# A change to a kernel

A Trainium2 kernel in raw Bass. Each change is traced through the code before it is run; then its result is given, and at the end why.

## The inputs

From the reference program:

~~~python
D_MODEL = 1024
BATCH = 1
SEQ = 1024
DEPTH = 1
CTX_LEN = 256
GRID_W = 64
MIX_WIDTH = D_MODEL
HY_WIDTH = MIX_WIDTH // 2
HG_WIDTH = MIX_WIDTH - HY_WIDTH
HG_HEADS = 4
HG_HEAD_DIM = HG_WIDTH // HG_HEADS
HY_ORDER = 2
HY_SHORT = 3
HY_BANDS = 16
HY_POS_DIM = 2 * HY_BANDS + 1
HY_FILTER_HIDDEN = 64
HY_DECAY_TARGET = 1e-2
HY_FAST_DECAY = 0.3
HY_SLOW_DECAY = 1.5
HY_WINDOW_SHIFT = 0.05
CHUNK = 64
N_EXPERTS = 16
CAPACITY_FACTOR = 2
EXPERT_FF = 2 * D_MODEL
IN_COLS = 3 * HY_WIDTH + 5 * HG_WIDTH
EPS = 1e-6
DEPTH_2 = 2
MIX_W = D_MODEL
FOURIER_W = MIX_W // 4
FOURIER_GROUPS = 4
FOURIER_GD = FOURIER_W // FOURIER_GROUPS
POOL_W = MIX_W // 4
POOL_WINDOWS = (2, 4, 8, 16)
POOL_GD = POOL_W // len(POOL_WINDOWS)
ATTN_W = MIX_W - FOURIER_W - POOL_W
QK_DIM = 64
V_DIM = 2 * QK_DIM
N_HEADS = ATTN_W // V_DIM
QK_W = N_HEADS * 2 * QK_DIM
Q_BLOCK = 128
ROPE_THETA = 10000.0
A_OFF = 0
B_OFF = A_OFF + FOURIER_W
Q_OFF = B_OFF + POOL_W
K_OFF = Q_OFF + QK_W
def setup_inputs(seed=0):
    out = dict(first_inputs(seed))
    for name, value in second_inputs(seed + 1).items():
        if name != "x":
            out[name + "_2"] = value
    return out
def setup_inputs(seed=0):
    import zlib
    import numpy as np
    out = dict(_drawn_inputs(seed))
    spreads = {}
    factors = {'ctx': 8.0,
     'c_ctx': 8.0,
     'hy_conv_b': 5.138,
     'hy_pos_b1': 3.801,
     'hy_freq1': 8.0,
     'hy_pos_b2': 3.218,
     'hy_freq2': 8.0,
     'hy_norm_g': 5.101,
     'hg_lb': 5.534,
     'hg_norm_g': 7.145,
     'norm2_g': 4.88,
     'ctx_2': 2.706,
     'norm_g_2': 4.217,
     'qk_norm_g_2': 8.0,
     'lam_vecs_2': 8.0,
     'subln_g_2': 7.177}
    for name, (base, spread) in spreads.items():
        noise = np.random.default_rng([zlib.crc32(name.encode()), seed]).standard_normal(out[name].shape)
        drawn = base * np.exp(spread * noise) if base else spread * noise
        out[name] = jnp.asarray(drawn.astype(out[name].dtype))
    for name, factor in factors.items():
        out[name] = (out[name] * factor).astype(out[name].dtype)
    return out
~~~

## The kernel

This version passes the check below. Parts that the changes do not touch are left out, as marked.

~~~python
import math
from contextlib import ExitStack, contextmanager
import concourse.bass as bass
import numpy as np
from concourse import mybir
F32 = mybir.dt.float32
F32R = mybir.dt.float32r
BF16 = mybir.dt.bfloat16
U32 = mybir.dt.uint32
ALU = mybir.AluOpType
ACT = mybir.ActivationFunctionType
AX = mybir.AxisListType.X
P = 128
D = 1024
KD = D // P
SEQ = 1024
NT = SEQ // P
CTX = 256
NC_ = CTX // P
TOK = SEQ + CTX
BANK = 512
GRID = 64
EPS = 1e-6
HY = 512
# ... lines 25 to 28 left out
E = 16
# ... lines 30 to 38 left out
QK = 64
QUARTER = SEQ // 4
# ... lines 41 to 44 left out
        self.sem, self.n = sem, 0
# ... lines 46 to 51 left out
        self.sem, self.base = sem, 0
    def at(self, k):
        return self.base + 16 * k
# ... lines 55 to 58 left out
        self.nc, self.io, self.tap = nc, io, tap
# ... lines 60 to 64 left out
        self.load = [Lane(self.sem(f"load_done_{i}")) for i in range(12)]
        self.store = [Lane(self.sem(f"store_done_{i}")) for i in range(8)]
        self.hstore = [Lane(self.sem(f"store_done_hw_{i}")) for i in range(8)]
    def sem(self, name):
        return self.stack.enter_context(self.nc.semaphore(name))
    def stored(self, eng, lanes):
        for lane in lanes:
            eng.wait_ge(lane.sem, lane.at(0))
    def dram(self, name, shape, dt=F32):
        kind = "ExternalOutput" if self.tap and name in self.tap else "Internal"
        return self.nc.dram_tensor(name, shape, dt, kind=kind).ap()
    def keep(self, name, shape, dt=F32):
        return self.stack.enter_context(self.nc.sbuf_tensor(name, shape, dt))
class Stage:
    def __init__(self, core, name):
        self.core, self.nc, self.name = core, core.nc, name
# ... lines 81 to 85 left out
    def sb(self, name, shape, dt=F32):
        return self.stack.enter_context(self.nc.sbuf_tensor(f"{self.name}_{name}", shape, dt))
# ... lines 88 to 90 left out
    def sem(self, name):
        core = self.core
        s = core.zeroed_sems.pop() if core.zeroed_sems else core.sem(f"stage_{core.n_stage_sems}_{self.name}_{name}")
        core.n_stage_sems += 1
        core.used_sems.append(s)
        return s
# ... lines 97 to 100 left out
        core = self.core
        mine, core.used_sems = core.used_sems, []
# ... lines 103 to 117 left out
        self.high, self.low = st.sb(name + "_high", shape, F32R), st.sb(name + "_low", shape, F32R)
# ... lines 119 to 125 left out
    at, n = {}, 0
    for name, k in vec:
        at[name] = n
        n += k
    return at, n
AT_A, N_A = offsets(VEC_A)
# ... lines 132 to 152 left out
        bank = st.banks(8)
        vecs, columns, silu_done, mods_done = (st.sem(x) for x in ("vecs", "columns", "silu", "mods"))
        cols_copied, w_used, bias_added = (st.sem(x) for x in ("cols_copied", "w_used", "bias_added"))
        high, low = st.sem("high"), st.sem("low")
# ... lines 157 to 274 left out
        self.core, self.nc = core, core.nc
# ... lines 276 to 279 left out
        self.acc = [[t[:, v * BANK:(v + 1) * BANK] for v in range(2)] for t in whole]
# ... lines 281 to 284 left out
        (self.half_used, self.summed, self.finished, self.biased, self.copied, self.picks, self.biases) = (
            st.sem(k) for k in ("vec_half_used", "vec_summed", "vec_finished", "vec_biased", "vec_copied", "vec_picks", "vec_biases"))
# ... lines 287 to 293 left out
        j, half = divmod(h, 2)
# ... lines 295 to 297 left out
        kind, g = self.jobs[j]
# ... lines 299 to 303 left out
        for to, g in self.bias_of:
# ... lines 305 to 307 left out
        kind, _ = self.jobs[j]
# ... lines 309 to 330 left out
        kind, _ = self.jobs[j]
# ... lines 332 to 352 left out
        core, c0 = self.core, 4 * self.COLS[0]
# ... lines 354 to 370 left out
    def copy(self, act, j):
        r = j - self.NC
        act.wait_ge(self.finished, j + 1)
        self.reuse_row(act, r)
        self.nc.scalar.activation(self.rows[r % 2], self.row_bank[r % 2][0:2, :], ACT.Copy).then_inc(self.copied, 1)
    def store(self, sp, j):
        r = j - self.NC
        kind, g = self.jobs[j]
# ... lines 379 to 394 left out
        self.core, self.nc = core, core.nc
        self.N = len(LATE) - LATE_MID
        self.raw = [t.rearrange("p (k n) -> p k n", n=BANK) for t in x]
        self.acc = [[t[:, v * BANK:(v + 1) * BANK] for v in range(2)] for t in whole]
        self.rows = [t[0:2, 0:BANK] for t in spent]
        self.bank = banks
        self.high, self.low = ([t[:, 4 * v:4 * v + 4, :].rearrange("p h t -> p (h t)") for v in range(2)] for t in staged)
# ... lines 402 to 404 left out
        self.picks, self.used, self.summed, self.highs, self.lows, self.finished, self.copied = (
            st.sem("next_" + k) for k in ("picks", "used", "summed", "highs", "lows", "finished", "copied"))
# ... lines 407 to 453 left out
        to = self.bank[j % 2][0:2, :]
# ... lines 455 to 460 left out
    def copy(self, act, j):
        act.wait_ge(self.finished, j + 1)
        if j >= 2:
            act.wait_ge(self.kept[j % 2], 16 * (j // 2))
        else:
            act.wait_ge(self.core.store[j].sem, self.core.store[j].at(NT // 2))
        self.nc.scalar.activation(self.rows[j % 2], self.bank[j % 2][0:2, :], ACT.Copy).then_inc(self.copied, 1)
# ... lines 468 to 476 left out
        self.core, self.nc = core, core.nc
# ... lines 478 to 512 left out
    def keep(self, sp):
        sp.wait_ge(self.sines, 2)
        sp.dma_start(self.core.hy_wave, self.wave).then_inc(self.kept, 16)
class LateMods:
    RING, ROWS, N = 2, 2, LATE_MID
    def __init__(self, core, st, rows):
        self.core, self.nc = core, core.nc
        self.raw = [st.sb(f"raw{i}", [P, KD, BANK]) for i in range(self.RING)]
        self.rows = rows
        self.bank = st.banks(2)
        self.done, self.copied = (core.sem(f"late_{k}") for k in ("product", "rows_copied"))
        self.lane, self.kept = core.load[9:9 + self.RING], core.hstore[0:self.ROWS]
# ... lines 525 to 538 left out
    def copy(self, act, j):
        act.wait_ge(self.done, j + 1)
        if j >= self.ROWS:
            act.wait_ge(self.kept[j % self.ROWS].sem, self.kept[j % self.ROWS].at(j // self.ROWS))
        self.nc.scalar.activation(self.rows[j % self.ROWS][:, :], self.bank[j % 2][0:2, :], ACT.Copy).then_inc(self.copied, 1)
# ... lines 544 to 555 left out
def stage_front(core, name, segs, order, groups, rope=None, space=None, late=None, given=None, follow=False, mod=None,
# ... lines 557 to 565 left out
    N, G = len(jobs), len(groups)
    first, final = {}, {}
    for i, (g, _) in enumerate(jobs):
        first.setdefault(g, i)
        final[g] = i
# ... lines 571 to 574 left out
    R = len(turned_of)
    n_q = sum(1 for i in turned_of if jobs[i][1][4][0] == 0)
    HM = 2 * HEADS2
    units, u = [], 0
# ... lines 579 to 582 left out
    RX, RS, NB, KP = 4, 6, 4, 4
    with Stage(core, name) as st:
# ... lines 585 to 603 left out
        whole = [whole0 if ahead and i == 0 else st.sb(f"whole{i}", [P, KD, P]) for i in range(2)]
        passed = whole[1][:, :, :].rearrange("p k t -> p (k t)") if space else junk
        ss, rms, rstd = st.sb("ss", [P, n]), st.sb("rms", [P, n]), st.sb("rstd", [P, n])
        bank = st.banks(8)
        (rms_done, xn_done, turned, out_a, out_v, split, done, copied_a, copied_v, high, low, w_free) = (
            st.sem(k) for k in ("rms", "xn", "turned", "out_a", "out_v", "split", "product", "copied_a", "copied_v",
                                "high", "low", "w_free"))
        if R:
            gain, heads_rms = st.sb("gain", [P, 2, QK]), st.sb("heads_rms", [P, R, HM])
# ... lines 613 to 661 left out
        with st.block() as block:
# ... lines 663 to 782 left out
                def keep(t):
                    pool.wait_ge(rescaled, t - FIRST + 1)
                    pool.dma_start(core.x2[(t - FIRST) * P:(t - FIRST + 1) * P, :], x2[t % 2]).then_inc(core.store[t % 2].sem, 16)
# ... lines 786 to 1001 left out
            def _(dve):
# ... lines 1003 to 1047 left out
                def total(a):
# ... lines 1049 to 1139 left out
HY_RAW, HY_EARLY = 2, 3
class HyenaStart:
    def __init__(self, core):
        win, wave, w_in, skip = core.filter_in
        rest = win[:, :, :].rearrange("p j c -> p (j c)")
        self.raw = [rest[:, i * SEQ:(i + 1) * SEQ] for i in range(HY_RAW)]
        self.fold = [[rest[:, HY_RAW * SEQ + (2 * i + s) * (SEQ // 2):HY_RAW * SEQ + (2 * i + s + 1) * (SEQ // 2)]
                      for s in range(2)] for i in range(2)]
        self.mix = [wave[:, :]] + [w[:, :, :].rearrange("p s c -> p (s c)") for w in w_in]
# ... lines 1149 to 1154 left out
def load_hyena_raw(core, sp, i):
    raw, lane = hyena_raw(core, i)
    sp.dma_start(raw, core.proj_t[i * P:(i + 1) * P, 0:SEQ]).then_inc(lane.sem, 16)
def short_conv(core, step, i, to):
    w0, b0 = AT_A["hy_conv_w"], AT_A["hy_conv_b"]
    nc, raw = core.nc, hyena_raw(core, i)[0]
    w = [core.col_a[:, w0 + 12 * j + i:w0 + 12 * j + i + 1] for j in range(3)]
    r, m = raw.rearrange("p (r c) -> p r c", c=GRID), to.rearrange("p (r c) -> p r c", c=GRID)
    step(nc.vector.tensor_scalar(to, raw, w[1], core.col_a[:, b0 + i:b0 + i + 1], ALU.mult, ALU.add))
    step(nc.vector.scalar_tensor_tensor(m[:, :, 1:GRID], r[:, :, 0:GRID - 1], w[0], m[:, :, 1:GRID], ALU.mult, ALU.add))
    return nc.vector.scalar_tensor_tensor(m[:, :, 0:GRID - 1], r[:, :, 1:GRID], w[2], m[:, :, 0:GRID - 1], ALU.mult, ALU.add)
def hyena_fold(core, n, tile, natural):
    half = SEQ // 2
    add, sub = core.hyena_start.fold[n % 2]
    lo, hi = tile[:, 1:half], tile[:, SEQ - 1:half:-1] if natural else tile[:, half + 1:SEQ]
    core.nc.gpsimd.tensor_copy(add[:, 0:1], tile[:, half:half + 1])
    core.nc.gpsimd.tensor_copy(sub[:, 0:1], tile[:, 0:1])
    core.nc.gpsimd.tensor_tensor(add[:, 1:half], lo, hi, ALU.add)
    return core.nc.gpsimd.tensor_tensor(sub[:, 1:half], lo, hi, ALU.subtract)
# ... lines 1174 to 1186 stand in the diff
        tab_odd = [st.sb(k, [P, HF, SEQ // 2]) for k in ("cos_odd", "sin_odd")]
        tab_even = [st.sb(k, [P, HF, SEQ // 4]) for k in ("cos_even", "sin_even")]
        wave_high, hs = st.sb("wave_high", [P, SEQ], F32R), st.sb("hs", [P, SEQ], F32R)
        w_fold = st.sb("w_fold", [P, 2, 2, HY])
        w_high, w_low = (st.sb(k, [P, 2, 2, HY], F32R) for k in ("w_high", "w_low"))
        lag0 = st.sb("lag0", [P, 2])
# ... lines 1193 to 1216 stand in the diff
                core.stored(sp, core.hstore[0:6])
                sp.dma_start(lag0[:, :], io["t_lag0"]).then_inc(windows, 16)
                for tab, part, loaded in ((tab_odd, "odd", odd_tables), (tab_even, "even", even_tables)):
                    for i, k in enumerate(("cos", "sin")):
                        sp.dma_start(tab[i][:, :, :], io[f"t_lag_{k}_{part}"].rearrange("(j p) k -> p j k", p=P)).then_inc(loaded, 16)
                n = 0
                for u, (o, g, s) in enumerate(units):
                    for f in (g, g + 2):
# ... lines 1225 to 1237 stand in the diff
                            n += 1
            @block.tensor
            def _(pe):
                def tap(o, t):
                    u, j = o * NT + t, ORDER[t]
                    if u >= 2:
                        pe.wait_ge(windowed, u - 1)
                    for s in range(2):
                        b, x = bank[2 * (u % 2) + s][:, :], hs[:, j * P:(j + 1) * P]
                        nc.tensor.matmul(b, x, w_high[:, o, s, :], start=True, stop=False)
                        last = nc.tensor.matmul(b, x, w_low[:, o, s, :], start=False, stop=True)
# ... lines 1249 to 1255 stand in the diff
                    f = g + 2 * kind
                    return nc.tensor.matmul(bank[spec_bank(q)][:, :], tab_odd[s][:, j, f * P:(f + 1) * P], fold[o][s][:, HF + j, :],
                                            start=(j == 0), stop=(j == HF - 1))
# ... lines 1259 to 1271 stand in the diff
                    else:
                        for i in range(2):
                            j = 2 * (kind - 2) + i
                            last = nc.tensor.matmul(bank[spec_bank(q)][:, :], tab_even[s][:, j, g * P:(g + 1) * P],
                                                    fold[o][s][:, j, :], start=(i == 0), stop=(i == 1))
                    last.then_inc(spec, 1)
                pe.wait_ge(split, 1)
                pe.wait_ge(high, 2)
                pe.wait_ge(wsplit, 1)
                pe.wait_ge(ones_set, 1)
                tap(0, 0)
                tap(0, 1)
                for t in range(NT):
                    if t + 2 < NT:
                        tap(0, t + 2)
                    if t < HF:
                        pe.wait_ge(windowed, t + 1)
                        if t == 0:
                            pe.wait_ge(odd_tables, 32)
                        for q in range(4):
                            last = odd_term(q, t)
# ... lines 1293 to 1314 stand in the diff
                def first_tile(o):
                    u = o * NT + ORDER.index(0)
                    act.wait_ge(taps, u + 1)
                    if o == 0:
                        act.wait_ge(split, 1)
                        act.wait_ge(windows, 16)
                    for s in range(2):
                        last = nc.scalar.activation(first[s], bank[2 * (u % 2) + s][:, :], ACT.Copy, scale=lag0[:, 0:1])
                    last.then_inc(firsts, 1)
                act.wait_ge(core.load[8].sem, core.load[8].at(2))
                nc.scalar.activation(wave_high[HFF:P, :], wave[HFF:P, :], ACT.Copy).then_inc(high, 1)
                nc.scalar.activation(hs[0:HFF, :], wave[0:HFF, :], ACT.Copy).then_inc(high, 1)
# ... lines 1327 to 1368 stand in the diff
                def fold_weights(o):
                    nc.vector.tensor_tensor(w_fold[:, o, 0, :], w_in[o][:, 0, :], w_in[o][:, 1, :], ALU.add)
                    nc.vector.tensor_tensor(w_fold[:, o, 1, :], w_in[o][:, 0, :], w_in[o][:, 1, :], ALU.subtract).then_inc(wfold, 1)
                def split_weights(o):
                    dve.wait_ge(whigh, o + 1)
                    nc.vector.tensor_tensor(w_low[0:HFF, o, :, :], w_fold[0:HFF, o, :, :], w_high[0:HFF, o, :, :].bitcast(F32),
                                            ALU.subtract).then_inc(wsplit, 1)
                def window(o, t):
                    u, j = o * NT + t, ORDER[t]
                    dve.wait_ge(taps, u + 1)
                    a, b = bank[2 * (u % 2)][:, :], bank[2 * (u % 2) + 1][:, :]
                    if j == 0:
                        dve.wait_ge(firsts, o + 1)
                        nc.vector.scalar_tensor_tensor(first[0], b, lag0[:, 1:2], first[0], ALU.mult, ALU.add)
                        step(nc.vector.scalar_tensor_tensor(first[1], a, lag0[:, 1:2], first[1], ALU.mult, ALU.add))
                        a, b = first
                    nc.vector.tensor_tensor(fold[o][0][:, j, :], a, win[:, j, :], ALU.mult)
                    nc.vector.tensor_tensor(fold[o][1][:, j, :], b, win[:, j, :], ALU.mult).then_inc(windowed, 1)
                def size(o, t):
# ... lines 1388 to 1420 stand in the diff
                nc.vector.tensor_tensor(hs[HFF:P, :], wave[HFF:P, :], wave_high[HFF:P, :].bitcast(F32), ALU.subtract).then_inc(split, 1)
                split_weights(0)
# ... lines 1423 to 1430 stand in the diff
                    if t:
                        size(0, t - 1)
# ... lines 1433 to 1455 stand in the diff
            core.load[j].close(len(range(j, HY_EARLY, HY_RAW)))
# ... lines 1457 to 1474 left out
    for to, s in ((r0, d), (c, 1 - d)):
# ... lines 1476 to 1480 left out
    for to, s in ((r0, d), (c, 1 - d)):
# ... lines 1482 to 1486 left out
def hgrn_queries(nc, q, gate, r0, c):
    pairs, gates = [[2, SEQ // 2], [1, 2]], [[2, SEQ // 2], [TOK + 1, 2]]
# ... lines 1489 to 1492 left out
def stage_hyena(core, name="hyena"):
    nc, io = core.nc, core.io
    CH, TH = HY // P, SEQ // 2
    HB, FT, UN = BANK // 2, TH // P, 2 * TH // P
    RAW, RSP = 3, 2
    HELPED = range(CH + 2, 3 * CH)
    with Stage(core, name) as st:
        start = core.hyena_start
        st.sb("started", [P, KD * BANK + 4 * D])
        mix = start.mix + [st.sb(f"mix{i}", [P, SEQ])[:, :] for i in range(HY_EARLY, 3 * CH)]
        forward = st.sb("forward", [P, 8 * SEQ + 16 * HY])
        start.extra = st.sb("raw2", [P, SEQ])[:, :]
        at = [0]
# ... lines 1506 to 1509 left out
        spec = [take(4 * HY).rearrange("p (q c) -> p q c", c=HY) for f in range(RSP)]
# ... lines 1511 to 1517 left out
        copied = start.spare
        sm, df = term[0][0], term[0][1]
        ones = st.sb("ones", [P, P])
        bank = st.banks(8)
# ... lines 1522 to 1548 left out
        with st.block() as block:
# ... lines 1550 to 1569 left out
            def _(pool):
                core.stored(pool, core.hstore[0:6])
                nc.gpsimd.memset(ones[:, :], 1.0).then_inc(ones_set, 1)
                for o in range(2):
# ... lines 1574 to 1581 left out
                    for f in range(FT):
                        F, Q = o * FT + f, o * (FT - 1) + f
# ... lines 1584 to 1606 left out
            def _(act):
# ... lines 1608 to 1629 left out
                def copy_half(n):
                    o, f, s, even, odd = unit(n)
# ... lines 1632 to 1635 left out
                def side_term(i, r):
                    w0, b0 = AT_A["hy_conv_w"], AT_A["hy_conv_b"]
                    if r == 0:
                        lane, count = raw_lane(i)
# ... lines 1640 to 1642 left out
                        nc.scalar.activation(mix[i], hyena_raw(core, i)[0], ACT.Identity,
                                             scale=core.col_a[:, w0 + 12 + i:w0 + 12 + i + 1], bias=core.col_a[:, b0 + i:b0 + i + 1])
# ... lines 1645 to 1647 left out
                    last = nc.scalar.activation(sides(i)[r - 1], raw, ACT.Copy,
                                                scale=core.col_a[:, w0 + 12 * j + i:w0 + 12 * j + i + 1])
# ... lines 1650 to 1661 left out
                def square(c):
                    act.wait_ge(y_done, c + 1)
                    core.act(act, nc.scalar.activation(mix[CH + c][:, :], mix[2 * CH + c][:, :], ACT.Square))
                    nc.scalar.activation(mix[c][:, :], mix[2 * CH + c][:, :], ACT.Copy,
                                         scale=core.col_a[:, AT_A["hy_norm_g"] + c:AT_A["hy_norm_g"] + c + 1]
# ... lines 1667 to 1717 left out
            def _(pe):
# ... lines 1719 to 1733 left out
                def forward(n, c0, c1):
                    o, f, s, even, odd = unit(n)
# ... lines 1736 to 1825 left out
            def _(dve):
                step = lambda ins: core.dve(dve, ins)
                def conv(i):
                    lane, count = raw_lane(i)
# ... lines 1830 to 1832 left out
                def conv_with_sides(i):
                    m = mix[i].rearrange("p (r c) -> p r c", c=GRID)
                    before, behind = sides(i)
# ... lines 1836 to 1840 left out
                def part(n):
                    o, f, s, even, odd = unit(n)
# ... lines 1843 to 1845 left out
                    nc.vector.tensor_tensor(even[:, :], even[:, :], copied[n % 2], ALU.subtract).then_inc(parted, 1)
                    dve.wait_ge(parted, n + 1)
                    return odd[:, :], even[:, :]
                def sum_products(o, f):
                    n, F = UN * o + 2 * f, o * FT + f
                    a, b, e = slots(o, f)
                    lane, t = core.load[4 + F % RSP], term[F % 2]
                    c_, c1_, d_, d1_ = (spec[F % RSP][:, i, :] for i in range(4))
                    u_, v1_ = part(n)
                    dve.wait_ge(lane.sem, lane.at(2 * (F // RSP + 1)))
# ... lines 1856 to 1863 left out
                def difference_products(o, f):
# ... lines 1865 to 1874 left out
                    if f == 0:
                        nc.vector.tensor_tensor(G[1][:, a, :], v_, c_, ALU.mult)
                        step(nc.vector.tensor_tensor(G[1][:, b, :], u1_, c1_, ALU.mult))
                        dve.sem_inc(q_ready, 1)
                        dve.sem_inc(released, 1)
# ... lines 1880 to 1884 left out
                    dve.sem_inc(q_ready, 1)
                    if last:
# ... lines 1887 to 1889 left out
                        dve.sem_inc(q_last, 1)
                    dve.sem_inc(released, 1)
                def natural(t):
                    return t.rearrange("p (i h) -> p h i", h=2)
                def halved(t):
                    return t.rearrange("p (h i) -> p h i", h=2)
# ... lines 1896 to 1901 stand in the diff
                    step(nc.vector.tensor_tensor(natural(sm[:, :]), halved(a[:, :]), halved(b), ALU.add))
                    nc.vector.tensor_tensor(natural(df[:, :]), halved(a[:, :]), halved(b), ALU.subtract)
                    step(nc.vector.tensor_copy(sm[:, 0:1], b[:, 0:1]))
                    if o:
# ... lines 1906 to 1915 stand in the diff
                        dve.wait_ge(lohi, CH - HY_EARLY + c + 1)
                def head_begin():
# ... lines 1918 to 1921 left out
                def last_fold():
                    n = 2 * CH - 1
                    half, tile = SEQ // 2, mix[CH - 1]
                    add, sub = fs[n % 2]
# ... lines 1926 to 1931 left out
                for i in range(HY_EARLY, CH):
                    conv(i)
                    dve.sem_inc(lohi, 1)
# ... lines 1935 to 1966 left out
def stage_hgrn(core, name="hgrn"):
    nc, io = core.nc, core.io
    H, TL, UT = HG_HEADS, NT + NC_, NT // 2
    ORDER = [[NT + c for c in range(NC_)] + list(range(NT)), [NT + c for c in reversed(range(NC_))] + list(reversed(range(NT)))]
# ... lines 1971 to 1979 left out
        core.out_raw = out_st.sb("raw", [P, 4, BANK])[:, :, :]
        core.out_y = tuple(out_st.sb(k, [P, 4, P], F32R)[:, :, :] for k in ("y_high", "y_low"))
        core.out_split = split_high[:, :, :], out_st.sb("split_low", [P, 4, BANK], F32R)[:, :, :]
    with Stage(core, name) as st:
# ... lines 1984 to 1992 left out
        R = [[head.r0, st.sb("r01", [P, 2 * TOK])[:, :]], [head.r1] + [st.sb(f"r1{i}", [P, 2 * TOK])[:, :] for i in (1, 2)]]
# ... lines 1994 to 1996 left out
        core.out_w = st.sb("out_w", [P, 4, BANK])
# ... lines 1998 to 2000 left out
        core.out_first = out_o, out_g
        core.out_hyena = head.out_hyena.rearrange("p (k t) -> p k t", t=P)
        core.out_early, core.out_piece = st.dma_sem("out_early"), st.dma_sem("out_piece")
        bank = st.banks(8)
# ... lines 2005 to 2014 left out
        def total(j):
# ... lines 2016 to 2019 left out
        def final(h, d, array, t):
# ... lines 2021 to 2393 left out
def stage_mix_norm(core, raw, yo, hT, logits, name="mixout"):
    nc, io = core.nc, core.io
    H = HG_HEADS
    WP = 4
    RY, RX = 3, 4
# ... lines 2399 to 2410 left out
        w1_high, _, w1_low = piece("w1_high"), piece("split_high"), piece("w1_low")
# ... lines 2412 to 2418 left out
        bank = st.banks(7)
        routing, routed, hyena_rest = st.sem("routing"), st.sem("routed"), st.sem("hyena_rest")
        hyena, gain, rooted, silu, gated, turned, placed, done, added, w_high, w_low, y_high, y_low = (
            st.sem(k) for k in ("hyena", "gain", "rooted", "silu", "gated", "turned", "placed", "product", "added",
                                "w_high", "w_low", "y_high", "y_low"))
# ... lines 2424 to 2687 left out
def stage_router(core, scores, raw, late, first, name="router"):
# ... lines 2689 to 2692 left out
        aff, mx, sm = st.sb("aff", [P, NT, E]), st.sb("mx", [P, NT]), st.sb("sm", [P, NT])
# ... lines 2694 to 2699 left out
        tri, ones = st.sb("tri", [P, P], BF16), st.sb("ones", [P, P], BF16)
# ... lines 2701 to 2703 left out
        bank = st.banks(4)
# ... lines 2705 to 2707 left out
        inputs, less, exps, ready, turned, split, consts, listed, lists_turned, halved, reversed_, bound, spread = (
            st.sem(k) for k in ("inputs", "less", "exps", "ready", "turned", "split", "consts", "listed", "lists_turned",
                                "halved", "reversed", "bound", "spread"))
# ... lines 2711 to 2881 left out
def stage_moe(core, raw, yo, first, late, follow, name="moe"):
# ... lines 2883 to 2888 left out
        bank = st.banks(8)
        gathered, xturn, xwhole, scattered = first.gathered, first.xturn, first.xwhole, core.scattered
        high, low, xplaced = first.high, first.low, first.xplaced
# ... lines 2892 to 2896 left out
        core.last_scatter = last_scatter
        (gain, w_used, silu, hidden, hturn, hhigh, hplaced, yout) = (
            st.sem(k) for k in ("gain", "w_used", "silu", "hidden",
                                "h_turned", "h_high", "h_placed", "y_out"))
# ... lines 2901 to 3112 left out
def stage_attend(core, l, tiles_q, y_att, ahead, name):
# ... lines 3114 to 3116 left out
    N = len(items)
# ... lines 3118 to 3314 left out
def stage_mix2(core, l, segs, a, tab, y_att, y_mix, raw, name):
# ... lines 3316 to 3320 left out
    with Stage(core, name) as st:
        eo = [st.sb(f"eo{i}", [P, 2, QUARTER]) for i in range(2)]
        tabc = [st.sb(f"tabc{i}", [P, NC_, CTX]) for i in range(2)]
        F = [[st.sb(f"f{cs}{c}", [P, W]) for c in range(2)] for cs in range(2)]
# ... lines 3325 to 3356 left out
        with st.block() as block:
# ... lines 3358 to 3411 left out
                def sums(m):
                    hd, (c0, n) = m // len(cols), cols[m % len(cols)]
                    if m == 0:
                        pe.wait_ge(ones_set, 1)
                    pe.wait_ge(squared, m + 1)
                    for j in range(n // P):
                        col = hd * TL + c0 // P + j
                        last = nc.tensor.matmul(bank[6][:, col:col + 1], square[m % RQ][:, j * P:(j + 1) * P], ones[:, 0:1],
                                                start=True, stop=True)
                    last.then_inc(summed, 1)
# ... lines 3422 to 3474 left out
            def _(act):
# ... lines 3476 to 3486 left out
                for i, (cs, c, t0, nt) in enumerate(fjobs):
# ... lines 3488 to 3499 left out
                    if i == 3:
                        act.wait_ge(summed, NM)
                        nc.scalar.activation(rms[:, :], bank[6][:, 0:HEADS2 * TL], ACT.Sqrt, bias=core.eps[:, 0:1],
                                             scale=1.0 / P).then_inc(rooted, 1)
# ... lines 3504 to 3581 left out
def stage_out2(core, l, halves, raw, space, rows, following, name):
# ... lines 3583 to 3586 left out
    with Stage(core, name) as st:
# ... lines 3588 to 3596 left out
        gates, done, scaled, added, w_high, w_low, y_high, y_low = (st.sem(k) for k in (
            "gates", "product", "scaled", "added", "w_high", "w_low", "y_high", "y_low"))
        with st.block() as block:
# ... lines 3600 to 3644 left out
            def _(pe):
                for n in range(2 * n_tiles):
                    t, half = divmod(n, 2)
                    if n >= 8:
                        pe.wait_ge(scaled, n - 7)
# ... lines 3650 to 3658 left out
            def _(dve):
# ... lines 3660 to 3667 left out
                for n in range(2 * n_tiles):
# ... lines 3669 to 3674 left out
                    nc.vector.tensor_tensor(out[t % 3][:, c], bank[n % 8][:, :], gate[rows[t][2]][:, c],
                                            ALU.mult).then_inc(scaled, 1)
                    dve.wait_ge(scaled, n + 1)
# ... lines 3678 to 3699 left out
def build_program(nc, io, out, tap=None, upto=99):
    core = Core(nc, io, tap)
    with core.stack:
        core.ident = core.keep("ident", [P, P])
        core.col_a, core.col_b = core.keep("col_a", [P, N_A]), core.keep("col_b", [P, N_B])
        core.col_c = core.keep("col_c", [HFF, 4])
        core.lb = core.keep("lb", [P, 2, 8])
        core.mod1 = core.keep("mod1", [P, 48, 2])
        core.mod2 = [core.keep(f"mod2_{l}", [P, 24, 2]) for l in range(2)]
# ... lines 3709 to 3714 stand in the diff
                         core.dram("mod_rows3", [2, 24 * P])]
        for name, f in STAGES[:upto]:
# ... lines 3717 to 3990 left out
~~~

## The check

Each version is built for the chip and then run in the instruction-level simulator with its race detector on. The run must end, and the outputs must be finite and agree with the reference within bounds. A version can fail by a data race, a semaphore race, a deadlock, NaN or inf, wrong values, a read of memory that it has not written, or a refusal by the build. The simulator fills memory that was never written with NaN and refuses most reads of bytes that still belong to an earlier tile. The race detector takes semaphore waits and drains, with what follows from them, as order. Queue order serves between TensorE's matmuls and transposes, except in the row-tile case below; on another engine it does not order a compute instruction's write after an earlier compute instruction's read, whatever the distance. It also counts as data races, when nothing orders them, two engines on one PSUM bank and 32-partition quadrant, reads included; two matmuls from different row tiles of one tiling mode into one bank and quadrant; and two Pool instructions in which different Q7 cores both read or both write the same 16 partitions, the cores being counted from each operand's start partition. A wait on an engine's compute instruction covers its earlier compute instructions. Most reads of SBUF or PSUM bytes last written under another tensor's name are refused, padding included.

## Change 1, to the kernel above

~~~diff
--- before.py
+++ after.py
@@ -1174,13 +1174,17 @@
 def stage_filter(core, name="filter"):
     nc, io = core.nc, core.io
     HF = NT // 2
+    CH = HY // P
     RS = 6
-    ORDER = (4, 5, 6, 7, 0, 1, 2, 3)
-    units = [(o, g, s) for o in range(2) for g in range(2) for s in range(2)]
-    subs = [(0, 0), (0, 1), (1, 0), (1, 1), (0, 2), (0, 3), (1, 2), (1, 3)] + [(u, kind) for u in range(2, 8) for kind in range(4)]
+    ORDER = (4, 5, 6, 7, 2, 3, 0, 1)
+    units = [(o, g, s) for o in range(2) for g in range(2) for s in ((0, 1) if o or g else (1, 0))]
+    subs = [(0, 0), (0, 1), (1, 0), (1, 1), (2, 0), (0, 3), (1, 3), (0, 2), (1, 2), (2, 3), (2, 2), (2, 1),
+            (3, 0), (3, 3), (3, 2), (3, 1), (4, 0), (4, 1), (4, 3), (4, 2)] + [(u, kind) for u in range(5, 8) for kind in (0, 3, 2, 1)]
     NQ = len(subs) // 2
-    tap_before = {4: 1, 5: 2, 7: 3, 9: 4, 10: 5, 12: 6, 14: 7}
-    convs, folds = {NQ + 5: 0, NQ + 7: 1, NQ + 13: 2}, {5: 0, 6: 1}
+    where = {sub: q for q, sub in enumerate(subs)}
+    tap_before = {4: 0, 6: 1, 7: 2, 8: 3, 10: 4, 11: 5, 12: 6, 14: 7}
+    NORM_AT = (4, NQ + 1)
+    convs, folds = {4: 0, 5: 1, 6: 2}, {5: 0, 6: 1}
     with Stage(core, name) as st:
         st.sb("inputs", [P, KD * BANK + 4 * D])
         win, wave, w_in, skip = core.filter_in
@@ -1193,24 +1197,27 @@
         fold = [[st.sb(f"sum{o}", [P, NT, HY]), st.sb(f"dif{o}", [P, NT, HY])] for o in range(2)]
         whole, first = [st.sb(f"abs{i}", [P, 2, HY]) for i in range(2)], [wave_high[:, i * HY:(i + 1) * HY].bitcast(F32) for i in range(2)]
         acc = [st.sb(f"acc{o}", [P, HY]) for o in range(2)]
-        odd = [[st.sb(f"odd{i}{j}", [P, HY]) for j in range(2)] for i in range(2)]
-        half = [[st.sb(f"even_even{i}", [P, HY]), st.sb(f"even_odd{i}", [P, HY])] for i in range(2)]
+        odd = [[st.sb(f"odd{i}{j}", [P, HY]) for j in range(2)] for i in range(3)]
+        half = [st.sb(f"even_odd{i}", [P, HY]) for i in range(2)]
         total = [st.sb(f"even{i}", [P, HY]) for i in range(2)]
-        gain = st.sb("gain", [P, HY])
+        skip_row = st.sb("skip_row", [P, HY])
         ones = st.sb("ones", [P, P])
         out = [st.sb(f"out{i}", [P, HY]) for i in range(RS)]
         bank = st.banks(8)
-        windows, odd_tables, even_tables, high, split, wfold, whigh, wsplit, taps, windowed, summed, normed, norm_read, gains, \
-            spec, scaled, final, ones_set, absd, maxed, firsts = (st.sem(k) for k in (
+        windows, odd_tables, even_tables, high, split, wfold, whigh, wsplit, taps, windowed, summed, normed, norm_read, skipped, \
+            spec, copied, paired, final_sum, final_dif, ones_set, absd, maxed, firsts = (st.sem(k) for k in (
                 "windows", "odd_tables", "even_tables", "wave_high", "wave_split", "w_fold", "w_high", "w_split", "taps",
-                "windowed", "summed", "normed", "norm_read", "gains", "spec", "scaled", "final", "ones", "abs", "maxed", "firsts"))
+                "windowed", "summed", "normed", "norm_read", "skipped", "spec", "copied", "paired", "final_sum", "final_dif", "ones",
+                "abs", "maxed", "firsts"))
         core.hyena_start = start = HyenaStart(core)
         conv_done = st.sem("conv")
         NORM = (2, 3)
         def spec_bank(q):
             return 4 + q % 4 if q < NQ else (4 + q) % 8
-        def unit_whole(u):
-            return max(q for q, (v, _) in enumerate(subs) if v == u) + 1
+        def copies(q):
+            return sum(kind != 2 for u, kind in subs[:q])
+        def pairs(q):
+            return sum(kind == 2 for u, kind in subs[:q])
         with st.block() as block:
             @block.sync
             def _(sp):
@@ -1225,13 +1232,14 @@
                         for m in range(2):
                             if n == 17:
                                 sp.wait_ge(windowed, 2 * NT)
+                                sp.wait_ge(skipped, 2)
                                 sp.wait_ge(wsplit, 2)
                                 for c in range(HY_RAW):
                                     load_hyena_raw(core, sp, c)
                             if n == 23:
                                 sp.wait_ge(conv_done, 1)
                                 load_hyena_raw(core, sp, 2)
-                            sp.wait_ge(final, n + 1)
+                            sp.wait_ge(final_sum if f == g else final_dif, 2 * u + m + 1)
                             row = (f + m * HF) * P
                             sp.dma_start(core.spectra[o, s, row:row + P, :], out[n % RS][:, :]
                                          ).then_inc(core.hstore[n % RS].sem, 16)
@@ -1249,7 +1257,9 @@
                     last.then_inc(taps, 1)
                 def norm(o):
                     pe.wait_ge(summed, NT * (o + 1))
-                    nc.tensor.matmul(bank[NORM[o]][:, :], ones[:, :], acc[o][:, :], start=True, stop=True).then_inc(normed, 1)
+                    for c in range(CH):
+                        nc.tensor.matmul(bank[NORM[1]][:, c:c + 1], acc[o][:, c * P:(c + 1) * P], ones[:, 0:1], start=True, stop=True)
+                    nc.tensor.matmul(bank[NORM[0]][0:1, :], ones[:, 0:1], acc[o][:, :], start=True, stop=True).then_inc(normed, 1)
                 def odd_term(q, j):
                     u, kind = subs[q]
                     o, g, s = units[u]
@@ -1259,13 +1269,16 @@
                 def transform(q):
                     u, kind = subs[q]
                     o, g, s = units[u]
-                    if q >= NQ + 8:
-                        pe.wait_ge(scaled, q - 7)
-                    elif q >= NQ + 4:
-                        if spec_bank(q) == NORM[1]:
-                            pe.wait_ge(norm_read, 2)
-                    elif q >= 4:
-                        pe.wait_ge(scaled, q - 3)
+                    before = q - 4 if q < NQ + 4 else q - 8
+                    if NQ + 4 <= q < NQ + 8:
+                        if spec_bank(q) == NORM[0]:
+                            pe.wait_ge(norm_read, 4)
+                    elif before >= 0 and subs[before][1] == 2:
+                        pe.wait_ge(paired, pairs(before + 1))
+                    elif before >= 0:
+                        pe.wait_ge(copied, copies(before + 1))
+                    if kind == 2 and s == 0:
+                        pe.wait_ge(skipped, o + 1)
                     if kind < 2:
                         for j in range(HF):
                             last = odd_term(q, j)
@@ -1293,22 +1306,26 @@
                             if t == HF - 1:
                                 last.then_inc(spec, 1)
                 pe.wait_ge(wsplit, 2)
+                tap(1, tap_before[4])
+                transform(4)
                 norm(0)
-                tap(1, 0)
-                pe.wait_ge(norm_read, 1)
                 pe.wait_ge(even_tables, 32)
-                for q in range(4, NQ):
+                for q in range(5, NQ):
                     if q in tap_before:
+                        if tap_before[q] == 1:
+                            pe.wait_ge(norm_read, 2)
                         tap(1, tap_before[q])
+                    if q < 7:
+                        pe.wait_ge(windowed, 6)
+                    elif q < 9:
+                        pe.wait_ge(windowed, NT)
                     transform(q)
                 pe.wait_ge(windowed, NT + HF)
                 transform(NQ)
                 transform(NQ + 1)
                 pe.wait_ge(windowed, 2 * NT)
-                transform(NQ + 2)
-                transform(NQ + 3)
                 norm(1)
-                for q in range(NQ + 4, 2 * NQ):
+                for q in range(NQ + 2, 2 * NQ):
                     transform(q)
             @block.scalar
             def _(act):
@@ -1327,42 +1344,70 @@
                 for o in range(2):
                     act.wait_ge(wfold, o + 1)
                     nc.scalar.activation(w_high[:, o, :, :], w_fold[:, o, :, :], ACT.Copy).then_inc(whigh, 1)
-                for u in range(2 * NT):
-                    o, t = divmod(u, NT)
-                    if ORDER[(t + 1) % NT] == 0:
+                def size(o, t):
+                    u = o * NT + t
+                    if ORDER[t] == 0:
                         first_tile(o)
                     act.wait_ge(windowed, u + 1)
                     if u >= 2:
                         act.wait_ge(summed, u - 1)
                     nc.scalar.activation(whole[u % 2][:, 0, :], fold[o][0][:, ORDER[t], :], ACT.Abs)
                     nc.scalar.activation(whole[u % 2][:, 1, :], fold[o][1][:, ORDER[t], :], ACT.Abs).then_inc(absd, 1)
+                def copy(q):
+                    u, kind = subs[q]
+                    act.wait_ge(spec, q + 1)
+                    if kind == 0 and u >= 3:
+                        act.wait_ge(final_sum, 2 * (u - 2))
+                    if kind == 1 and u >= 3:
+                        act.wait_ge(final_dif, 2 * (u - 2))
+                    if kind == 3 and u >= 2:
+                        act.wait_ge(final_dif, 2 * (u - 1))
+                    to = odd[u % 3][kind] if kind < 2 else half[u % 2]
+                    nc.scalar.activation(to[:, :], bank[spec_bank(q)][:, :], ACT.Copy).then_inc(copied, 1)
+                for t in range(NT):
+                    size(0, t)
+                    if t == 5:
+                        for q in range(4):
+                            copy(q)
+                for q in range(4, 2 * NQ):
+                    if q in tap_before:
+                        size(1, tap_before[q])
+                    if subs[q][1] != 2:
+                        copy(q)
             @block.gpsimd
             def _(pool):
                 core.pool(pool, nc.gpsimd.memset(ones[:, :], 1.0))
                 nc.gpsimd.memset(w_low[HFF:P, :, :, :].bitcast(F32), 0.0).then_inc(ones_set, 1)
+                def size(o, t):
+                    u = o * NT + t
+                    pool.wait_ge(maxed, u + 1)
+                    if t == 0:
+                        pool.sem_inc(summed, 1)
+                        return
+                    pool.wait_ge(summed, u)
+                    nc.gpsimd.tensor_tensor(acc[o][:, :], acc[o][:, :], whole[u % 2][:, 0, :], ALU.add).then_inc(summed, 1)
+                def sums(u):
+                    o, g, s = units[u]
+                    pool.wait_ge(paired, pairs(where[u, 2] + 1))
+                    pool.wait_ge(copied, copies(where[u, 0] + 1))
+                    e, x = total[u % 2][:, :], odd[u % 3][0][:, :]
+                    for m in range(2):
+                        n = 4 * u + m
+                        if n >= RS:
+                            pool.wait_ge(core.hstore[n % RS].sem, core.hstore[n % RS].at(n // RS))
+                        a, b = (e, x) if s == 0 else (x, e)
+                        nc.gpsimd.tensor_tensor(out[n % RS][:, :], a, b, ALU.subtract if m else ALU.add).then_inc(final_sum, 1)
                 for t in range(NT):
-                    pool.wait_ge(maxed, t + 1)
-                    if t:
-                        pool.wait_ge(summed, t)
-                        nc.gpsimd.tensor_tensor(acc[0][:, :], acc[0][:, :], whole[t % 2][:, 0, :], ALU.add).then_inc(summed, 1)
-                    else:
-                        pool.sem_inc(summed, 1)
-                n = 0
-                for u, (o, g, s) in enumerate(units):
-                    pool.wait_ge(scaled, unit_whole(u))
-                    ee, eo, e = half[u % 2][0][:, :], half[u % 2][1][:, :], total[u % 2][:, :]
-                    nc.gpsimd.tensor_tensor(e, ee, eo, ALU.add)
-                    core.pool(pool, nc.gpsimd.tensor_tensor(eo, ee, eo, ALU.subtract))
-                    for x, y in ((e, odd[u % 2][0][:, :]), (eo, odd[u % 2][1][:, :])):
-                        for m in range(2):
-                            if n >= RS:
-                                pool.wait_ge(core.hstore[n % RS].sem, core.hstore[n % RS].at(n // RS))
-                            a, b = (x, y) if s == 0 else (y, x)
-                            nc.gpsimd.tensor_tensor(out[n % RS][:, :], a, b, ALU.subtract if m else ALU.add).then_inc(final, 1)
-                            n += 1
-                    if u in folds:
-                        pool.wait_ge(conv_done, folds[u] + 1)
-                        hyena_fold(core, folds[u], start.mix[folds[u]], True)
+                    size(0, t)
+                for q in range(4, 2 * NQ):
+                    if q in tap_before:
+                        size(1, tap_before[q])
+                    u, kind = subs[q]
+                    if kind == 2:
+                        sums(u)
+                        if u in folds:
+                            pool.wait_ge(conv_done, folds[u] + 1)
+                            hyena_fold(core, folds[u], start.mix[folds[u]], True)
             @block.vector
             def _(dve):
                 step = lambda ins: core.dve(dve, ins)
@@ -1388,33 +1433,37 @@
                     u = o * NT + t
                     a, b = (whole[u % 2][:, r, :] for r in range(2))
                     dve.wait_ge(absd, u + 1)
-                    ins = nc.vector.tensor_tensor(a if t else acc[o][:, :], a, b, ALU.max)
-                    if o == 0:
-                        ins.then_inc(maxed, 1)
-                        return
-                    if t:
-                        step(ins)
-                        ins = nc.vector.tensor_tensor(acc[o][:, :], acc[o][:, :], a, ALU.add)
-                    ins.then_inc(summed, 1)
-                    dve.wait_ge(summed, u + 1)
+                    nc.vector.tensor_tensor(a if t else acc[o][:, :], a, b, ALU.max).then_inc(maxed, 1)
                 def gain_of(o):
+                    gain = core.hy_gain[:, o, :]
                     dve.wait_ge(normed, o + 1)
-                    nc.vector.tensor_scalar(gain[:, :], bank[NORM[o]][:, :], EPS, 2.0 * SEQ, ALU.add, ALU.mult).then_inc(norm_read, 1)
-                    dve.wait_ge(norm_read, o + 1)
-                    nc.vector.reciprocal(gain[:, :], gain[:, :]).then_inc(gains, 1)
-                    dve.wait_ge(gains, o + 1)
-                def scale(q):
-                    u, kind = subs[q]
+                    nc.vector.tensor_scalar(gain, bank[NORM[1]][:, 0:CH], EPS, 2.0 * SEQ, ALU.add, ALU.mult).then_inc(norm_read, 1)
+                    nc.vector.scalar_tensor_tensor(skip_row[0:1, :], bank[NORM[0]][0:1, :], EPS, skip[o][0:1, :], ALU.add, ALU.mult
+                                                   ).then_inc(norm_read, 1)
+                    dve.wait_ge(norm_read, 2 * o + 2)
+                    lag = fold[o][0][0:1, 0, :]
+                    nc.vector.tensor_tensor(lag, lag, skip_row[0:1, :], ALU.add).then_inc(skipped, 1)
+                    step(nc.vector.reciprocal(gain, gain))
+                def pair(u):
+                    q = where[u, 2]
+                    ee, eo, e = bank[spec_bank(q)][:, :], half[u % 2][:, :], total[u % 2][:, :]
+                    dve.wait_ge(spec, q + 1)
+                    dve.wait_ge(copied, copies(where[u, 3] + 1))
+                    if u >= 2:
+                        dve.wait_ge(final_sum, 2 * (u - 1))
+                    nc.vector.tensor_tensor(e, ee, eo, ALU.add)
+                    step(nc.vector.tensor_tensor(eo, ee, eo, ALU.subtract))
+                    dve.sem_inc(paired, 1)
+                def sums(u):
                     o, g, s = units[u]
-                    if u >= 2 and kind == 0:
-                        dve.wait_ge(final, 4 * (u - 1))
-                    dve.wait_ge(spec, q + 1)
-                    to = odd[u % 2][kind][:, :] if kind < 2 else half[u % 2][kind - 2][:, :]
-                    ins = nc.vector.tensor_tensor(to, bank[spec_bank(q)][:, :], gain[:, :], ALU.mult)
-                    if s == 0 and kind == 2:
-                        step(ins)
-                        ins = nc.vector.tensor_tensor(to, to, skip[o], ALU.add)
-                    ins.then_inc(scaled, 1)
+                    eo, x = half[u % 2][:, :], odd[u % 3][1][:, :]
+                    dve.wait_ge(copied, copies(where[u, 1] + 1))
+                    for m in range(2):
+                        n = 4 * u + 2 + m
+                        if n >= RS:
+                            dve.wait_ge(core.hstore[n % RS].sem, core.hstore[n % RS].at(n // RS))
+                        a, b = (eo, x) if s == 0 else (x, eo)
+                        nc.vector.tensor_tensor(out[n % RS][:, :], a, b, ALU.subtract if m else ALU.add).then_inc(final_dif, 1)
                 dve.wait_ge(core.load[9].sem, core.load[9].at(4))
                 fold_weights(0)
                 dve.wait_ge(high, 1)
@@ -1423,8 +1472,6 @@
                 fold_weights(1)
                 dve.wait_ge(windows, 16)
                 dve.wait_ge(core.load[10].sem, core.load[10].at(2))
-                for o in range(2):
-                    step(nc.vector.tensor_scalar(skip[o], skip[o], 0.5 / SEQ, None, ALU.mult))
                 dve.wait_ge(core.load[11].sem, core.load[11].at(1))
                 for t in range(NT):
                     window(0, t)
@@ -1433,23 +1480,26 @@
                     if t == 1:
                         split_weights(1)
                 size(0, NT - 1)
-                gain_of(0)
-                for q in range(NQ):
-                    scale(q)
-                    if q == 1:
-                        window(1, 0)
+                for q in range(4, 2 * NQ):
                     if q in tap_before:
-                        window(1, tap_before[q])
-                        size(1, tap_before[q] - 1)
-                size(1, NT - 1)
-                gain_of(1)
-                for q in range(NQ, 2 * NQ):
-                    scale(q)
-                    c = convs.get(q)
-                    if c is not None:
-                        lane = core.load[c % HY_RAW]
-                        dve.wait_ge(lane.sem, lane.at(c // HY_RAW + 1))
-                        short_conv(core, step, c, start.mix[c]).then_inc(conv_done, 1)
+                        t = tap_before[q]
+                        window(1, t)
+                        if t:
+                            size(1, t - 1)
+                        if t == NT - 1:
+                            size(1, t)
+                    if q in NORM_AT:
+                        gain_of(NORM_AT.index(q))
+                    u, kind = subs[q]
+                    if kind == 2:
+                        pair(u)
+                    if q == max(where[u, 1], where[u, 2]):
+                        sums(u)
+                        c = convs.get(u)
+                        if c is not None:
+                            lane = core.load[c % HY_RAW]
+                            dve.wait_ge(lane.sem, lane.at(c // HY_RAW + 1))
+                            short_conv(core, step, c, start.mix[c]).then_inc(conv_done, 1)
         for j in range(RS):
             core.hstore[j].close(len(range(j, 4 * len(units), RS)))
         for j in range(HY_RAW):
@@ -1896,6 +1946,7 @@
                 def finish(n):
                     o, c = divmod(n, CH)
                     a, b = result(n)[0], copied[n % 2]
+                    gain = core.hy_gain[:, o, c:c + 1]
                     x = mix[(o + 1) * CH + c]
                     to = x if o else mix[c]
                     dve.wait_ge(b_copied, n + 1)
@@ -1906,10 +1957,10 @@
                         mid, rest_of = x[:, TH:TH + 1], x[:, SEQ - 1:TH:-1]
                     else:
                         mid, rest_of = to[:, TH:TH + 1], to[:, TH + 1:SEQ]
-                    nc.vector.tensor_tensor(to[:, 0:TH], sm[:, :], x[:, 0:TH], ALU.mult)
-                    nc.vector.tensor_tensor(mid, a[:, 0:1], x[:, TH:TH + 1], ALU.mult)
-                    nc.vector.tensor_tensor(rest_of, df[:, 1:TH], x[:, SEQ - 1:TH:-1], ALU.mult
-                                            ).then_inc(y_done if o else lohi, 1)
+                    nc.vector.scalar_tensor_tensor(to[:, 0:TH], sm[:, :], gain, x[:, 0:TH], ALU.mult, ALU.mult)
+                    nc.vector.scalar_tensor_tensor(mid, a[:, 0:1], gain, x[:, TH:TH + 1], ALU.mult, ALU.mult)
+                    nc.vector.scalar_tensor_tensor(rest_of, df[:, 1:TH], gain, x[:, SEQ - 1:TH:-1], ALU.mult, ALU.mult
+                                                   ).then_inc(y_done if o else lohi, 1)
                     if o:
                         dve.wait_ge(y_done, c + 1)
                     else:
@@ -3709,6 +3760,7 @@
         core.sc = [core.keep(f"sc{i}", [P, 8]) for i in range(7)]
         core.eps, core.silu = core.keep("eps", [P, 1]), core.keep("silu", [P, 32])
         core.head0 = core.keep("head0", [P, 2, HG_HEADS])
+        core.hy_gain = core.keep("hy_gain", [P, 2, HY // P])
         core.hy_rms, core.hy_rstd = core.keep("hy_rms", [P, NT]), core.keep("hy_rstd", [P, NT])
         core.moe_idx, core.moe_gate = core.keep("moe_idx", [P, E], U32), core.keep("moe_gate", [P, E])
         core.mod_rows = [core.dram("mod_rows1", [2, 48 * P]), core.dram("mod_rows2", [2, 24 * P]),
~~~

### Trace

1. Hunks in order.
- Header: `ORDER`, `units` (u0 is now s=1), `subs`, `tap_before`, `NORM_AT`, and `convs` keyed by u.
- Buffers: `odd` 2x2 to 3x2, `half` 4 tiles to 2, `gain` replaced by `skip_row`. Semaphores `gains, scaled, final` go; `skipped, copied, paired, final_sum, final_dif` come.
- SP: wait on `skipped`, split final waits.
- PE: `norm` into banks 3 (4 columns) and 2 (row 0), new bank waits, new order.
- ACT: spectrum copies, `size` interleaved.
- Pool: all sums into `acc`, sum outputs.
- DVE: `gain_of`, `pair`, difference outputs, scaling gone.
- stage_hyena `finish`: multiplies by `core.hy_gain`. build_program: keeps `hy_gain`.

2. Space. `odd` grows by 2 tiles of 2048 B and `half` shrinks by 2, so the stage is level. `hy_gain` adds 2·4·4 = 32 B per partition; the total cannot be formed. There are two more stage semaphores.

3. Tables. The q list is: 0-3 (0,0),(0,1),(1,0),(1,1); 4 (2,0); 5 (0,3); 6 (1,3); 7 (0,2); 8 (1,2); 9 (2,3); 10 (2,2); 11 (2,1); 12-15 u3 as 0,3,2,1; 16-19 u4 as 0,1,3,2; then u5-u7 as 0,3,2,1. That makes 32 entries, each of the 8·4 pairs once, and NQ=16. Kind-2 entries come in order of u, and so do the difference points max(where[u,1],where[u,2]) = 7,8,11,15,19,23,27,31. SP's `2 * u + m + 1` therefore matches both final counters.

4. Is each tile windowed before use? q0-3 use tiles 4-7, windowed 1-4. q4 follows `tap(1,0)`, which waited windowed 7. q5,q6 read tiles 2,3 under `wait_ge(windowed, 6)`. q7 reads tiles 0,1 under windowed 8. q16,17 wait for 12, the rest for 16. Closed.

5. PSUM banks. Taps use 0,1 (even u) and 2,3 (odd u). `norm(0)` needs summed 8, which implies windowed 8, so banks 2,3 are free. `tap(1,1)` at q6 rewrites them after `wait_ge(norm_read, 2)`, reached only when both reads of `gain_of(0)` are done. q11 uses bank 7 after paired 1 (q7); q12 uses bank 4 after paired 2 (q8); q18 uses bank 6 after paired 4 (q14). q20,21 use banks 0,1 after windowed 16; q22 uses bank 2 after norm_read 4, and bank 3 follows in PE order. q24 uses bank 4 after the q16 copy. In the norm each column is one complete start/stop matmul, and start clears bits, not data, as the Trainium skill's PSUM page says. No conflict.

6. Buffer reuse. `odd[u % 3][0]` was last read by Pool for u-3; `final_sum, 2 * (u - 2)` covers it, and kind 1 has the same count on final_dif. `half[u%2]` waits final_dif 2(u-1), which is u-2's difference. `total[u%2]` waits final_sum 2(u-1). `out[n%6]` waits the lane for n-6 on both producers; n=8 by Pool waits for n=2's store. All match.

7. Does `pool.sem_inc(summed, 1)` for u=8 race with the unfinished add of u=7? Its wait is only maxed 9. maxed 9 comes from DVE `size(1,0)` at q6, after `gain_of(0)` at q4 waited normed 1, and PE issued that norm after summed 8. So the add has completed. Later adds each wait `summed, u`.

8. Deadlock, start. ACT stops at t=5 for copies 0-3, needing spec 4. PE reaches those after tap(0,5) and windowed 4, which need nothing from ACT beyond what it gives before these copies. DVE `window(0,6)` (j=0) needs firsts, which ACT gives in size(0,6) after the copies. Runs on.

9. Deadlock, middle. Pool at q7 runs `size(1,2)` first, needing maxed 11, given by DVE at q8 before pair(1) and sums(1). DVE sums(1) then waits for stores n=0,1, which Pool's sums(0) now feeds. At q8 Pool needs maxed 12, given by DVE q10 before anything that needs sums(1). DVE sums(2) at q11 needs n=4,5, and Pool has what it needs. DVE q12 waits for firsts 2; ACT needs windowed 14 and summed 12 before that, both reached. DVE q14 needs absd 16: ACT needs windowed 16 and summed 14, the latter from Pool size(1,5) on maxed 14 from DVE q12. No cycle.

10. Deadlock, last part. PE runs 16, 17, norm(1); DVE `gain_of(1)` at q17 gives skipped 2 and norm_read 4. PE q19 waits for skipped 2. SP at n=17 waits for skipped 2, already given; conv(0) at u=4 then gets raw 0. Pool's fold at q22 wants conv_done 1, given at DVE q19; SP n=23 wants the same. DVE sums(5) needs stores 16,17, which SP issues before n=23. Pool's second fold wants conv_done 2, given at DVE q23. conv(2) at u=6 uses the second load on lane 0. Runs to the end.

11. Lag-0 update: `nc.vector.tensor_tensor(lag, lag, skip_row[0:1, :], ALU.add)` rewrites a row of `fold[o][0]`. Readers are ACT's Abs, finished before normed, and kind-2 s=0 transforms q8,q10,q19,q26, each behind `pe.wait_ge(skipped, o + 1)`. `skip_row` and `gain` are read after `norm_read, 2 * o + 2`. `skip_row` is rewritten for o=1 after the step on the reciprocal. One PSUM and one SBUF input each, which the DVE allows.

12. Values. Before: ee/((n+EPS)·2·SEQ) + skip·0.5/SEQ. Now ee gains skip·(n+EPS), and the later factor 1/((n+EPS)·2·SEQ) gives skip/(2·SEQ), the same. This assumes table entry 1 at lag 0 for cos; the table is unseen, but lag 0 is in tile 0 row 0, as the handling of `lag0` shows. The gain per channel is column c of `acc[o][:, c*P:(c+1)*P]`, on the partitions of `mix` block c. Spectra to sm, df, a are linear in the filter, and all three output pieces in `finish` are multiplied. Norms exclude skip, since it is added afterwards.

13. `pair`: e = ee + eo, then `eo = ee - eo` with no wait between. Is the second write a race with the first read? By the stated rule, DVE queue order does not order a write after an earlier read, so this is open. The removed Pool code, which passed, had the very shape: `tensor_tensor(e, ee, eo, ALU.add)` then `core.pool(pool, ...tensor_tensor(eo, ee, eo, ...))`, where the wait comes only after the second. The second instruction itself rereads every byte of eo at the same addresses before overwriting it, in an in-order elementwise stream. The ScalarE/VectorE queues are strict FIFO, per the Trainium skill's PSUM page, and the skill's drain account holds the next op until the pipe empties. Physically the values are safe; the detector's view remains a residual risk, weakened by the accepted Pool pair.

14. `hy_gain` is written by DVE for both o over all partitions, with a step after each reciprocal, and read in a later stage by DVE. Early convs write wave and w_in, whose last reads precede many DVE waits. The win region receives raw after windowed 16. Closed.

15. Weighing: counters, banks, values and progress agree. The riskiest new access is the rewrite of the lag-0 row while PE transforms run, closed by `pe.wait_ge(skipped, o + 1)`. The only unease left is the unwaited in-place subtraction in `pair`, possible rather than certain. The forecast is a pass.

Verdict before the run: it passes the check (chance of passing: 77 in 100).

### Result

The version passed the check. It also gave the right result on a Trainium2 chip.

## Why change 1 passed

A near version deadlocked:

~~~text
DeadlockException: Deadlock detected!
simulate(): machine quiescent with 45 timeline(s) still parked — deadlock:
  core 0 I-3869: parked on SemWait { wait: SyncWait { sync_type: semaphore, id: 179, ant_name: Some("stage_55_filter_final_sum"), wait_mode: sem_ge_imm, wait_value: Some(1), wait_reg: None }, receive_overhead_ns: 0 }
  core 0 I-4068: parked on SemWait { wait: SyncWait { sync_type: semaphore, id: 132, ant_name: Some("stage_1_mods_columns"), wait_mode: sem_ge_imm, wait_value: Some(12), wait_reg: None }, receive_overhead_ns: 29 }
[cut]
~~~

From that version to this one:

~~~diff
--- before.py
+++ after.py
@@ -1178,6 +1178,6 @@
     RS = 6
     ORDER = (4, 5, 6, 7, 2, 3, 0, 1)
-    units = [(o, g, s) for o in range(2) for g in range(2) for s in range(2)]
-    subs = [(0, 0), (0, 1), (1, 0), (1, 1), (2, 0), (0, 3), (1, 3), (1, 2), (0, 2), (2, 3), (2, 2), (2, 1),
+    units = [(o, g, s) for o in range(2) for g in range(2) for s in ((0, 1) if o or g else (1, 0))]
+    subs = [(0, 0), (0, 1), (1, 0), (1, 1), (2, 0), (0, 3), (1, 3), (0, 2), (1, 2), (2, 3), (2, 2), (2, 1),
             (3, 0), (3, 3), (3, 2), (3, 1), (4, 0), (4, 1), (4, 3), (4, 2)] + [(u, kind) for u in range(5, 8) for kind in (0, 3, 2, 1)]
     NQ = len(subs) // 2
@@ -1185,5 +1185,5 @@
     tap_before = {4: 0, 6: 1, 7: 2, 8: 3, 10: 4, 11: 5, 12: 6, 14: 7}
     NORM_AT = (4, NQ + 1)
-    convs, folds = {5: 0, 6: 1, 7: 2}, {5: 0, 6: 1}
+    convs, folds = {4: 0, 5: 1, 6: 2}, {5: 0, 6: 1}
     with Stage(core, name) as st:
         st.sb("inputs", [P, KD * BANK + 4 * D])
@@ -1445,8 +1445,7 @@
                     nc.vector.tensor_tensor(lag, lag, skip_row[0:1, :], ALU.add).then_inc(skipped, 1)
                     step(nc.vector.reciprocal(gain, gain))
-                def sums(u):
-                    o, g, s = units[u]
+                def pair(u):
                     q = where[u, 2]
-                    ee, eo, e, x = bank[spec_bank(q)][:, :], half[u % 2][:, :], total[u % 2][:, :], odd[u % 3][1][:, :]
+                    ee, eo, e = bank[spec_bank(q)][:, :], half[u % 2][:, :], total[u % 2][:, :]
                     dve.wait_ge(spec, q + 1)
                     dve.wait_ge(copied, copies(where[u, 3] + 1))
@@ -1456,4 +1455,7 @@
                     step(nc.vector.tensor_tensor(eo, ee, eo, ALU.subtract))
                     dve.sem_inc(paired, 1)
+                def sums(u):
+                    o, g, s = units[u]
+                    eo, x = half[u % 2][:, :], odd[u % 3][1][:, :]
                     dve.wait_ge(copied, copies(where[u, 1] + 1))
                     for m in range(2):
@@ -1491,4 +1493,6 @@
                     u, kind = subs[q]
                     if kind == 2:
+                        pair(u)
+                    if q == max(where[u, 1], where[u, 2]):
                         sums(u)
                         c = convs.get(u)
~~~

The place most easily broken is the progress of DVE and Pool around q=7 and q=8. DVE's difference outputs of unit 1 are n=6 and 7, so they wait for the stores of n=0 and 1. SP issues those after Pool's `final_sum`. At q=7 Pool first runs `size(1, 2)`, which waits for `maxed` 11. DVE gives that only at q=8, through `size(1, tap_before[q] - 1)`.

In the near version q=7 was `(1, 2)`, and DVE's `sums` did both the pairing and the outputs. DVE stopped at n=6 on store 0, Pool on `maxed` 11, SP on `final_sum` 1. The message shows I-3869 parked on `stage_55_filter_final_sum`, value 1; the DVE and Pool members are likely, being cut.

Now q=7 is `(0, 2)`, whose outputs n=2 and 3 need no store. Unit 1 follows at q=8, after `maxed` 11. Unit 0 now takes s=1, so the transform at q=7 still needs no `skipped`.

`if q == max(where[u, 1], where[u, 2]):` prevents another cycle (not run): the old `sums(2)` at q=10 would wait for the copy of q=11, while ACT at q=11 first needs `windowed` 14, which DVE gives at q=11. The deciding rule comes from the code: each engine's in-order waits must leave no cycle.

The trace in hindsight. The forecast was right. Step 9 decided it: it places `maxed` 11 at DVE's q=8 "before pair(1) and sums(1)", and step 3's points 7, 8, 11 recount correctly.

Step 11 is false in "One PSUM and one SBUF input each": the add into `lag` has two SBUF inputs, both starting at partition 0, and the reciprocal has one SBUF input.

Step 13 is false in "holds the next op until the pipe empties": the Trainium skill's VectorE page says an op that is not held starts earlier, and both ops of `pair` start in the same quadrant. The pass settles that the detector accepts this pair.

Step 12 assumed the unprinted table's value at lag 0; the result agrees. Step 2 could not form the space total; the build accepts it.

To carry over. When several in-order engines walk one reordered list and share an output ring, trace for each ring wait which engine frees the slot and what that engine waits for first; a combined step that waits for a later list entry should be checked against the work queued before that entry.
